# A change to a kernel

A Trainium2 kernel in raw Bass for eight cores. Each change is traced through the code before it is run; then its result is given, and at the end why.

## The inputs

From the reference program:

~~~python
D_MODEL = 1024
BATCH = 1
SEQ = 512
DEPTH = 1
DEC_BATCH = 8
DEC_SEQ = 4
PAST_LEN = 4096
PAGE_SIZE = 128
S5_WIDTH = D_MODEL // 2
S5_GROUP = 16
S5_GROUPS = S5_WIDTH // S5_GROUP
S5_STATE = 64
RET_HEADS = 4
RET_DK = D_MODEL // 8
RET_DV = D_MODEL // 8
RET_WIDTH = RET_HEADS * RET_DV
RET_CHUNK = 128
MIX_WIDTH = S5_WIDTH + RET_WIDTH
IN_WIDTH = S5_WIDTH + RET_HEADS * (2 * RET_DK + 2 * RET_DV)
IN_SPLITS = (S5_WIDTH,
             S5_WIDTH + RET_HEADS * RET_DK,
             S5_WIDTH + 2 * RET_HEADS * RET_DK,
             S5_WIDTH + 2 * RET_HEADS * RET_DK + RET_WIDTH)
D_FF = ((8 * D_MODEL // 3 + 255) // 256) * 256
N_MOD = 9
ROPE_BASE = 10000.0
EPS = 1e-6
kernel_name = 'hymba_s5_retnet_macaron_adaln_step'
~~~

The reference program's inputs, by name, type and shape, before any split over the cores:

~~~text
x_prompt: float32 [1, 512, 1024]
x_sample: float32 [8, 4, 1024]
state_ssm_re: float32 [1, 8, 32, 64]
state_ssm_im: float32 [1, 8, 32, 64]
state_ret: float32 [1, 8, 4, 128, 128]
c_prompt: float32 [1, 1024]
c_sample: float32 [8, 1024]
w_ada: float32 [1, 1024, 9216]
b_ada: float32 [1, 9216]
norm_ffn1: float32 [1, 1024]
ffn1_w_in: float32 [1, 1024, 5632]
ffn1_w_out: float32 [1, 2816, 1024]
norm_mix: float32 [1, 1024]
w_in_mix: float32 [1, 1024, 2560]
s5_lambda_re: float32 [1, 32, 64]
s5_lambda_im: float32 [1, 32, 64]
s5_log_dt: float32 [1, 32]
s5_b_re: float32 [1, 32, 64, 16]
s5_b_im: float32 [1, 32, 64, 16]
s5_c_re: float32 [1, 32, 16, 64]
s5_c_im: float32 [1, 32, 16, 64]
s5_d: float32 [1, 512]
s5_w_glu: float32 [1, 512, 1024]
w_out_mix: float32 [1, 1024, 1024]
norm_ffn2: float32 [1, 1024]
ffn2_w_in: float32 [1, 1024, 5632]
ffn2_w_out: float32 [1, 2816, 1024]
w_ada_final: float32 [1024, 2048]
b_ada_final: float32 [2048]
norm_final: float32 [1024]
~~~

## The kernel

This version passes the check below. Parts that the changes do not touch are left out, as marked.

~~~python
from contextlib import ExitStack
import numpy as np
import concourse.bass as bass
from concourse import mybir
F32, F32R = mybir.dt.float32, mybir.dt.float32r
ALU, ACT = mybir.AluOpType, mybir.ActivationFunctionType
AX = mybir.AxisListType
P = 128
CORES = 8
D_MODEL, SEQ, DEC_BATCH, NS, PAST_LEN = 1024, 512, 8, 4, 4096
D_FF = ((8 * D_MODEL // 3 + 255) // 256) * 256
EPS = 1e-6
TOK = 512
OS, GB = 80, 8
# ... lines 15 to 17 left out
HALF = TOK // 2
DT = D_MODEL // P
FT = D_FF // P
HT = FT // 2
HEADS, DK, DV, HD = 4, P, P, 64
CT, NT = 4, 16
NC_ = 2
SLOT = 2048
RAW, HI = 3, 2
BANKS = 6
MOD_TILES = 11 * DT
SH1, SC1, G1, SH2, SC2, G2, SH3, SC3, G3, SHF, SCF = range(0, MOD_TILES, DT)
HALVES = (1, 0)
UP, DOWN = [0, HT + DT], [HT, 2 * HT + DT]
PROJ = 2 * (HT + DT)
PU, PK, PQ, PV, PG = range(PROJ, PROJ + 10, 2)
GLU = PROJ + 10
# ... lines 35 to 41 stand in the diff
ADA_DVE = [m for m in range(MOD_TILES) if m not in ADA_PE]
ADA_CHUNKS = len(ADA_DVE) // 2
ADA_LAST = 1
# ... lines 45 to 49 left out
def layout(*parts):
    at, out = 0, {}
# ... lines 52 to 61 left out
def ada_share(j, i):
# ... lines 63 to 65 left out
    lo, hi = (4 * ADA_CHUNKS * sum(room[:m]) // sum(room) for m in (n, n + 1))
    mid = (lo + hi + 1) // 2 if i < HT else hi
    return range(lo, mid), range(mid, hi)
class Steps:
    def __init__(self, eng, sem):
        self.eng, self.sem, self.k = eng, sem, 0
    def mark(self, ins):
        ins.then_inc(self.sem, 1)
        self.k += 1
    def wait(self):
        self.eng.wait_ge(self.sem, self.k)
    def step(self, ins):
        self.mark(ins)
        self.wait()
def build(nc, a):
    with ExitStack() as ctx:
        def sb(name, shape, dt=F32):
            return ctx.enter_context(nc.sbuf_tensor(name, shape, dt))
        def sem(name):
            return ctx.enter_context(nc.semaphore(name))
        def overlay(parts):
            out = []
            with ExitStack() as life:
                for name, shape, dt in parts:
                    out.append(life.enter_context(nc.sbuf_tensor(name, shape, dt)))
            return out
        x = sb("x", [P, DT, TOK])
        x_g = sb("x_g", [P, DT, GB])
        h_g = sb("h_g", [P, DT, GB])
# ... lines 95 to 107 stand in the diff
        s5t = sb("s5t", [P, 8, NT])
        r48, r128 = sb("r48", [P, NT]), sb("r128", [P, NT])
        l48, l128, enter = sb("l48", [P, 2, NT]), sb("l128", [P, 2, NT]), sb("enter", [P, 2, 2, NT])
        h_in, v_in, c4, c8 = sb("h_in", [P, 2, NT]), sb("v_in", [P, 2, 2, NT]), sb("c4", [P, 4, NT]), sb("c8", [P, 4, 2, NT])
        ssm_out = sb("ssm_out", [P, 2, NT, 3])
        rms = sb("rms", [P, 4])
        eps_t, zero = sb("eps_t", [P, 1]), sb("zero", [P, 2])
        epsm = sb("epsm", [P, HEADS, 2])
# ... lines 116 to 138 stand in the diff
        h32 = [sb(f"h32_{s}", [P, TOK]) for s in range(2)]
        sb("z_end", [P, TOK])
        sq, ssq = tmp, h32[0]
        nt_ring = h32[1]
        ada_pe = overlay([(f"ada_pe{i}", [P, SLOT], F32) for i in range(4)]) + late_slots
        _, nt = overlay([("ada_pe_", [P, 2, SLOT], F32), ("nt", [P, DT, TOK], F32)])
        ut, kt, vt, u4, prod, rot = overlay([("ut", [P, 4, 512], F32), ("kt", [P, 4, 512], F32), ("vt", [P, 4, 512], F32),
                                             ("u4", [P, CT, 4, OS], F32), ("prod", [P, 4 * 4 * OS], F32), ("rot", [P, 3, NT // 2, OS], F32)])
# ... lines 147 to 167 stand in the diff
        tok = [acc[i // 2][:, i % 2] for i in range(4)]
        own_a, own_b = acc[2][:, 0], acc[2][:, 1]
        pn0, pn1 = pn[:, 0], pn[:, 1]
        key = [own_a, own_b, pn0, pn1]
# ... lines 172 to 177 left out
        def own4(ap):
            return ap[:, 0:HEADS * OS].rearrange("p (c n) -> p c n", c=HEADS)
        ident = prmv("ident")
# ... lines 181 to 187 stand in the diff
        hi_ready, lo_ready, hi_first, lo_first = (sem(n) for n in ("hi_ready", "lo_ready", "hi_first", "lo_first"))
        acc_ready, freed_act, freed_dve = sem("acc_ready"), sem("freed_act"), sem("freed_dve")
        hid_hi_ready, hid_lo_ready = sem("hid_hi_ready"), sem("hid_lo_ready")
        sq_ready, sq_used, ssq_ready, ms_ready, root_ready, factor_ready, spread_ready = (sem(n) for n in (
            "sq_ready", "sq_used", "ssq_ready", "ms_ready", "root_ready", "factor_ready", "spread_ready"))
        x_ready, half_acc_ready, x_half_ready, sq_half_ready, nt_ready, h_hi_ready, h_lo_ready, hs_ready, hs_hi_ready, hs_lo_ready, nf_ready = (sem(n) for n in (
            "x_ready", "half_acc_ready", "x_half_ready", "sq_half_ready", "nt_ready", "h_hi_ready", "h_lo_ready", "hs_ready", "hs_hi_ready", "hs_lo_ready", "nf_ready"))
        eps_ready, shift_ready, s5_exp, s5_angle, s5_trig, pow_ready, table_ready = (sem(n) for n in (
            "eps_ready", "shift_ready", "s5_exp", "s5_angle", "s5_trig", "pow_ready", "table_ready"))
        rpow_ready, lamp_ready, bb_ready, turned, turn_read, lc_ready = (sem(n) for n in (
            "rpow_ready", "lamp_ready", "bb_ready", "turned", "turn_read", "lc_ready"))
        tok_ready, half_done, own_ready, tok_read, kt_ready, v_ready = (sem(n) for n in (
            "tok_ready", "half_done", "own_ready", "tok_read", "kt_ready", "v_ready"))
        own_rows_ready, own_turned, uo_ready, u4_clear, bu_done, bu_read, m_done, m_read, scanned = (sem(n) for n in (
            "own_rows_ready", "own_turned", "uo_ready", "u4_clear", "bu_done", "bu_read", "m_done", "m_read", "scanned"))
        xo_ready, y_done, y_ready, gelu_ready, ssm_ready = (sem(n) for n in (
            "xo_ready", "y_done", "y_ready", "gelu_ready", "ssm_ready"))
        swapped, rope_done, qd_ready, g_ready = (sem(n) for n in ("swapped", "rope_done", "qd_ready", "g_ready"))
        kturn, ko_ready, s_done, s_ready, sc_done, scm_ready, o_done, mv_ready, hrstd_ready, on_ready, onturn, r_ready = (sem(n) for n in (
            "kturn", "ko_ready", "s_done", "s_ready", "sc_done", "scm_ready", "o_done", "mv_ready", "hrstd_ready", "on_ready", "onturn", "r_ready"))
# ... lines 208 to 230 stand in the diff
        def used(c):
            if c < PROJ:
                j, i = divmod(c, HT + DT)
                return acc_ready, UNITS * j + (2 * i + 2 if i < HT else 2 * HT + i - HT + 1)
            if c < GLU:
# ... lines 236 to 248 left out
        def ring(t, cols):
            at = HALF * (t % 2)
            return nt_ring[:, at + cols.start % HALF:at + HALF]
        def bank(n):
            return acc[n % BANKS // 2][:, n % 2]
        def half_bank(m, s):
            return bank(2 * UNITS - DT + m + 2 * s)
        def unit_freed(n):
            j, i = divmod(n, UNITS)
            if i < 2 * HT and i % 2 == 0:
                return freed_act, HT * j + i // 2 + 1
# ... lines 260 to 265 stand in the diff
            return slice(HALF * q, HALF * (q + 1))
        block = ctx.enter_context(nc.Block())
        @block.sync
        def _(sp):
            def load_ada(i):
                if i >= 2:
                    sp.wait_ge(ada_done, i - 1)
                sp.dma_start(ada[i % 2][:], a["ada"][i].rearrange("p (t k) -> p t k", t=2)).then_inc(ada_in[i % 2], 16)
            def load_ada_pe(i):
                sp.dma_start(ada_pe[i][:], a["ada_pe"][i]).then_inc(ada_pe_in[i], 16)
            def source(c):
# ... lines 277 to 279 left out
                for first, name in ((DOWN2, "down2"), (UP2, "up2"), (OUT, "out"), (GLU, "glu"), (PROJ, "proj")):
                    if c >= first:
                        return a[name][c - first]
            def load_chunk(c):
# ... lines 284 to 295 stand in the diff
                src = source(c)
                sp.dma_start(buffer(c)[:, 0:src.shape[1]], src).then_inc(arrived(c)[0], 16)
            sp.dma_start(prm[:], a["prm"]).then_inc(prm_in, 16)
            for i in range(4):
                load_ada_pe(i)
            sp.dma_start(x[:], a["x"].rearrange("p (t n) -> p t n", t=DT)).then_inc(x_in, 16)
            sp.dma_start(x_g[:], a["x_g"].rearrange("p (t n) -> p t n", t=DT)).then_inc(x_in, 16)
# ... lines 303 to 306 left out
            sp.dma_start(c_row[:], a["c"].rearrange("p (c k) -> p c k", c=NC_)).then_inc(c_in, 16)
            load_chunk(2)
            sp.dma_start(lc[:], a["s5_c"].rearrange("p (t r c) -> p t r c", t=NT, r=2)).then_inc(lc_in, 16)
            ada_next = 0
            def load_ada_until(products):
                nonlocal ada_next
                while ada_next < ADA_CHUNKS and 4 * (ada_next - 1) <= products:
# ... lines 314 to 320 stand in the diff
                load_ada_until(after.stop)
                if c == DOWN[0]:
                    sp.dma_start(cst[:], a["cst"]).then_inc(cst_in, 16)
# ... lines 324 to 336 stand in the diff
                sp.dma_start(a["y"][:, half * b:half * (b + 1)], y_out[:, 4 * b:4 * b + 4].rearrange("p t n -> p (t n)")).then_inc(stored, 16)
            sp.wait_ge(stored, 64)
        @block.gpsimd
        def _(pool):
# ... lines 341 to 376 left out
            pool.sem_inc(pow_ready, 1)
# ... lines 378 to 380 left out
            pool.sem_inc(table_ready, 1)
            def lo_half(t, s):
                pool.wait_ge(h_hi_ready, DT * (1 + s) + t + 1)
                cols = half_cols(HALVES[s])
                tt(hl[:, t, 1, cols], ring(t, cols), hl[:, t, 0, cols].bitcast(F32), ALU.subtract).then_inc(h_lo_ready, 1)
# ... lines 386 to 395 left out
        def _(act):
            st = Steps(act, act_step)
            fn = nc.scalar.activation
            def copy(out, in_, scale=1.0):
                return fn(out, in_, ACT.Copy, scale=scale)
            def split_hi(c):
# ... lines 402 to 406 left out
                at, n = 0, HT * P if c < PROJ and c % (HT + DT) >= HT else SLOT
                if c == PU + 1:
                    at = SLOT // 2
# ... lines 410 to 416 left out
            def square_half(m, s):
                act.wait_ge(x_half_ready, 2 * s + m - DT + 3)
                act.wait_ge(sq_used, DT + m - 1)
                cols = half_cols(HALVES[s])
# ... lines 421 to 433 left out
            def hi_half(t, s):
                act.wait_ge(nt_ready, DT * (1 + s) + t + 1)
                cols = half_cols(HALVES[s])
# ... lines 437 to 534 left out
            def mask_u(t):
                copy(ut[:, t], tok[t], scale=cstv("valid")[:, t:t + 1]).then_inc(tok_read, 1)
            act.wait_ge(tok_ready, 1)
            mask_u(2)
            mask_u(3)
            act.wait_ge(tok_ready, 2)
            copy(own_rows[0:OS], tok[0][0:OS]).then_inc(own_rows_ready, 1)
# ... lines 542 to 548 left out
            copy(u_o[:], own4(tok[3])).then_inc(uo_ready, 1)
            act.wait_ge(tok_ready, 3)
            for t in range(4):
                copy(kt[:, t], key[t]).then_inc(kt_ready, 1)
            def read_rotary(to, swapped_to, src):
                copy(to[:], own4(src))
                copy(swapped_to[0:HD], own4(src)[HD:P])
                copy(swapped_to[HD:P], own4(src)[0:HD]).then_inc(swapped, 1)
            split_hi(PV)
            act.wait_ge(own_turned, 2)
            read_rotary(k_o, swp_k, own_a)
            split_hi(PV + 1)
            act.wait_ge(own_ready, 1)
            read_rotary(q_o, swp, own_b)
            act.wait_ge(tok_ready, 4)
# ... lines 564 to 629 stand in the diff
            st = Steps(dve, dve_step)
            v = nc.vector
# ... lines 632 to 653 left out
            def sum_squares(j, m):
                dve.wait_ge(sq_ready, DT * j + m + 1)
                if m == 1:
                    tt(ssq[:], sq[0][:], sq[1][:], ALU.add).then_inc(sq_used, 2)
                elif m > 1:
                    dve.wait_ge(sq_used, DT * j + m)
                    tt(ssq[:], ssq[:], sq[m % 2][:], ALU.add).then_inc(sq_used, 1)
                if m == DT - 1:
                    dve.wait_ge(sq_used, DT * (j + 1))
                    dve.sem_inc(ssq_ready, 1)
            def residual_group(m, src):
                return stt(out=x_g[:, m], in0=src[:, 0:GB], scalar=mod[:, G1 + m, 1:2], in1=x_g[:, m], op0=ALU.mult, op1=ALU.add)
            def residual_half(m, s):
                n, q = 2 * UNITS - DT + m, HALVES[s]
                dve.wait_ge(*((half_acc_ready, m - DT + 3) if s == 0 else (acc_ready, n + 1)))
                cols = half_cols(q)
# ... lines 670 to 673 left out
                if s == 1:
                    dve.sem_inc(freed_dve, 1)
                dve.sem_inc(x_half_ready, 1)
            def sum_half(m, s):
                cols = token_half(HALVES[s])
# ... lines 679 to 693 left out
            def scale_half(t, s):
                cols = half_cols(HALVES[s])
# ... lines 696 to 964 left out
            st.wait()
            dve.sem_inc(scanned, 1)
            split_lo(PV + 1)
            for b in range(2):
# ... lines 969 to 976 left out
                dve.sem_inc(xo_ready, 1)
            st.mark(v.tensor_copy(ssm_out[:, :, :, 0:2], z[:, :, :, NS - 1:NS + GB:GB]))
            v.tensor_copy(ssm_out[:, :, :, 2], z[:, :, :, OS - 1]).then_inc(ssm_ready, 1)
# ... lines 980 to 1001 left out
            dve.sem_inc(rope_done, 1)
# ... lines 1003 to 1005 left out
            for w in range(2):
                tt(q_dec[w][:], q_o[:], dec[:, w], ALU.mult).then_inc(qd_ready, 1)
# ... lines 1008 to 1028 stand in the diff
            st.wait()
            for h in range(HEADS):
                ins = v.bn_aggr(mv[0:OS, h], stat[0:OS, h])
# ... lines 1032 to 1034 left out
            dve.wait_ge(hrstd_ready, 1)
            dve.wait_ge(mv_ready, 1)
            st.wait()
# ... lines 1038 to 1057 stand in the diff
                st.step(tt(s_new[:, w].rearrange("p (h v) -> p h v", h=HEADS), s0[:, w].rearrange("p (h v) -> p h v", h=HEADS), g, ALU.mult))
# ... lines 1059 to 1080 stand in the diff
                for first in range(0, DT, tiles):
                    t = slice(first, first + tiles)
# ... lines 1083 to 1119 stand in the diff
            mm = nc.tensor.matmul
            def mean_square(n, tiles):
                pe.wait_ge(ssq_ready, n)
                for c in tiles:
                    ins = mm(pn1[:, HALF + c:HALF + c + 1], ssq[:, P * c:P * (c + 1)], prmv("mean")[:, 0:1], start=True, stop=True)
# ... lines 1125 to 1212 left out
            for j in range(2):
# ... lines 1214 to 1219 left out
                for m in range(DT if j == 0 else DT - 2):
                    unit(UNITS * j + 2 * HT + m, DOWN[j] + m, HT, down_w, hid,
                         ready=(lambda t, j=j: pe.wait_ge(hid_lo_ready, HT * j + t + 1)) if m == 0 else None,
                         between=two(lam_turn, 2 * m - 4) if j and m >= 2 else None)
            def half_unit(m, s, between=None):
                n, c, cols = 2 * UNITS - DT + m, PROJ - DT + m, token_half(HALVES[s])
                to = half_bank(m, s)
# ... lines 1227 to 1253 left out
            def past_sums(ct):
# ... lines 1255 to 1257 left out
                for r in range(2):
                    for t in range(4):
                        tile, at = 4 * ct + t, 64 * (4 * r + t)
# ... lines 1261 to 1265 left out
            def token_passes(c, k):
# ... lines 1267 to 1273 left out
                cols = slice(512 * (k % 4), 512 * (k % 4) + 512)
# ... lines 1275 to 1326 left out
            def own_projection(first, bank):
                for m in range(4):
                    for k in range(DT):
# ... lines 1330 to 1332 left out
                        for g in range(2):
                            at = 512 * (k % 4) + P * m + 64 * g
# ... lines 1335 to 1354 left out
            ins.then_inc(y_done, 1)
# ... lines 1356 to 1372 left out
            for i, to in enumerate((own_a, own_b)):
                pe.wait_ge(*arrived(GLU + i))
                w = buffer(GLU + i)
                for m in range(4):
                    for k in range(4):
                        for g in range(2):
                            at = 512 * k + P * m + 64 * g
                            ins = mm(to[64 * g:64 * (g + 1), OS * m:OS * (m + 1)], w[:, at:at + 64], y_o[:, k], start=(k == 0), stop=(k == 3))
                ins.then_inc(late_done, 1)
# ... lines 1382 to 1389 left out
            ins.then_inc(o_done, 1)
# ... lines 1391 to 1396 left out
            ins.then_inc(snew_done, 1)
            own_projection(PG, tok[1])
            pe.wait_ge(on_ready, 1)
            for h in range(HEADS):
# ... lines 1401 to 1483 stand in the diff
    if core == CORES - 1:
        return start, np.arange(OS), []
    prompt = np.arange(GB, OS) if core else np.arange(0)
    return start, prompt, [(0, core + 1 if core else 1)] + ([(GB, 0)] if core == 0 else [])
def constants(core):
# ... lines 1489 to 1492 left out
    last = core == CORES - 1
# ... lines 1494 to 1509 left out
    for at, _ in sampled:
# ... lines 1511 to 1518 left out
    for at, n, w in runs:
        step, cols = np.arange(n), slice(at, at + n)
# ... lines 1521 to 1535 left out
def kernel(**inputs):
# ... lines 1537 to 1539 left out
    one = {n: t[0] if t.shape[0] == 1 and n not in ("x_prompt", "c_prompt") else t for n, t in v.items()}
    both = {}
# ... lines 1542 to 1554 stand in the diff
        t[:, :, ADA_PE].reshape(2, 4, P, ADA_BLOCKS, 512).transpose(3, 0, 2, 1, 4)).reshape(-1, P, SLOT)
    both["ada"] = np.ascontiguousarray(t[:, :, ADA_DVE].reshape(DT * P, -1, 2, P).transpose(1, 3, 2, 0)).reshape(-1, P, SLOT)
# ... lines 1557 to 1580 left out
    for core in range(CORES):
# ... lines 1582 to 1586 left out
        for at, b in sampled:
# ... lines 1588 to 1598 left out
        for at, b in sampled:
# ... lines 1600 to 1613 left out
    for core, o in enumerate(out):
        start, prompt, sampled = roles(core)
        y = o["y"].reshape(P, DT, OS).transpose(2, 1, 0).reshape(OS, D_MODEL)
        ssm = o["ssm"].reshape(P, 2, NT, 3).transpose(1, 3, 2, 0).reshape(2, 3, 32, 64)
        ret = o["ret"].reshape(DK, 2, HEADS, DV).transpose(1, 2, 0, 3)
        y_prompt[0, start:start + len(prompt)] = y[prompt]
        for at, b in sampled:
# ... lines 1621 to 1625 left out
~~~

## The check

Each version is built for the chip and then run in the instruction-level simulator with its race detector on. The run must end, and the outputs must be finite and agree with the reference within bounds. A version can fail by a data race, a semaphore race, a deadlock, NaN or inf, wrong values, a read of memory that it has not written, or a refusal by the build. The simulator fills memory that was never written with NaN and refuses most reads of bytes that still belong to an earlier tile.

## Change 1, to the kernel above

~~~diff
--- before.py
+++ after.py
@@ -35,7 +35,8 @@
 OUT = GLU + 2
 UP2 = OUT + 4
 DOWN2 = UP2 + FT
-CHUNKS = DOWN2 + HT
+CHUNKS = DOWN2 + 2 * DT
+GROUPS = ((0, 4), (4, 6), (6, 8))
 UNITS = 2 * HT + DT
 ADA_PE = list(range(SC1, SC1 + DT)) + list(range(SH1, SH1 + DT))
 ADA_BLOCKS = len(ADA_PE) // 4
@@ -95,13 +96,13 @@
         cst = sb("cst", [P, CST_N])
         wlo = overlay([(f"wlo{s}", [P, SLOT], F32R) for s in range(RAW)])
         raw = [sb(f"raw{s}", [P, SLOT]) for s in range(RAW)]
+        hi_slots = overlay([(f"hi_slot{s}", [P, SLOT], F32) for s in range(HI)])
         whi = [sb(f"whi{s}", [P, SLOT], F32R) for s in range(HI)]
         mod = sb("mod", [P, MOD_TILES, NC_])
         prm = sb("prm", [P, PRM_N])
-        hid_o, = overlay([("hid_o", [P, FT, 2, OS], F32R)])
+        hid_o, = overlay([("hid_o", [P, FT, OS], F32)])
         et = sb("et", [P, 2, NT, P])
         late_eighth, = overlay([("late_eighth", [P, SLOT], F32)])
-        late_eighth_lo, = overlay([("late_eighth_lo", [P, SLOT], F32R)])
         lb = sb("lb", [P, CT, 2, P])
         lc = sb("lc", [P, NT, 2, 32])
         s5r, s5lam, s5beta, s5pow = sb("s5r", [P, NT]), sb("s5lam", [P, 2, NT]), sb("s5beta", [P, 2, NT]), sb("s5pow", [P, 2, 8, NT])
@@ -116,23 +117,22 @@
         stat, mv, hrstd = sb("stat", [P, HEADS, 6]), sb("mv", [P, HEADS, 2]), sb("hrstd", [P, HEADS, 1])
         b_raw, = overlay([("b_raw", [P, 2, NT, 16], F32)])
         nf = sb("nf", [P, DT, OS])
+        own_slot, = overlay([("own_slot", [P, SLOT], F32)])
         whi_u, = overlay([("whi_u", [P, SLOT], F32R)])
         r_pow, lam_p = overlay([("r_pow", [P, 2, 4, P], F32), ("lam_p", [P, 2, 4, P], F32)])
         u_o, k_o, q_o, swp, q_dec0, q_dec1 = (sb(n, [P, HEADS, OS]) for n in ("u_o", "k_o", "q_o", "swp", "q_dec0", "q_dec1"))
         q_dec, swp_k = (q_dec0, q_dec1), q_dec0
         own_rows = sb("own_rows", [P, 512])
         late_slots = overlay([(f"late{s}", [P, SLOT], F32) for s in range(4)])
-        late_lo = overlay([(f"late_lo{s}", [P, SLOT], F32R) for s in range(4)])
-        whi_out3 = late_lo[3]
         hl = sb("hl", [P, DT, 2, TOK], F32R)
         lam_t, = overlay([("lam_t", [P, 2, NT, P], F32)])
         more_slots = overlay([(f"more{s}", [P, SLOT], F32) for s in range(2)])
         more_lo = overlay([(f"more_lo{s}", [P, SLOT], F32R) for s in range(2)])
         ada = [sb(f"ada{s}", [P, 2, D_MODEL]) for s in range(2)]
         bb, bbc = overlay([("bb", [P, 2, NT, 32], F32), ("bbc", [P, CT, 3, 4, 16], F32)])
-        whi_c, = overlay([("whi_c", [P, SLOT], F32R)])
+        c_slot, = overlay([("c_slot", [P, SLOT], F32)])
         c_row = sb("c_row", [P, NC_, D_MODEL])
-        nf_hl, nt_o, y_out = overlay([("nf_hl", [P, DT, 2, OS], F32R), ("nt_o", [P, DT, OS], F32), ("y_out", [P, DT, OS], F32)])
+        nt_o, y_out = overlay([("nt_o", [P, DT, OS], F32), ("y_out", [P, DT, OS], F32)])
         z, = overlay([("z", [P, 2, NT, OS], F32)])
         _, b4 = overlay([("sq_", [P, 3, TOK], F32), ("b4", [P, 4, NT, 16], F32)])
         tmp = [sb(f"tmp{s}", [P, TOK]) for s in range(2)]
@@ -147,21 +147,18 @@
         _, red = overlay([("red_at", [P, 8704 + 3 * NT // 2 * OS], F32), ("red", [P, CT, 4, 4, 4], F32)])
         _, kr_tmp = overlay([("rot_at", [P, 8704], F32), ("kr_tmp", [P, 4, HEADS, HD], F32)])
         s0, s_new = overlay([("s0", [P, 2, HEADS * DV], F32), ("s_new", [P, 2, HEADS * DV], F32)])
-        _, res_rows, sig_, rstd_o = overlay([("ut_", [P, 4, 512], F32), ("res_rows", [P, D_MODEL], F32), ("sig", [P, CT, OS], F32), ("rstd_o", [P, OS], F32)])
+        _, sl0, sl1, sig, rstd_o = overlay([("ut_", [P, 4, 512], F32), ("sl0", [P, 2, OS], F32), ("sl1", [P, 2, OS], F32), ("sig", [P, CT, OS], F32),
+                                            ("rstd_o", [P, OS], F32)])
+        sl = (sl0, sl1)
         _, a_tab = overlay([("kt_", [P, 8, 512], F32), ("a_tab", [P, NT, OS], F32)])
-        _, whi_v = overlay([("kt_2", [P, 8, 512], F32), ("whi_v", [P, SLOT], F32R)])
-        _, ko0, ko1, scm, y_o, g_o, on, _, mix_hl, mix, gs = overlay(
+        _, v_slot = overlay([("kt_2", [P, 8, 512], F32), ("v_slot", [P, SLOT], F32)])
+        _, ko0, ko1, scm, y_o, g_o, on, _, mix, gs = overlay(
             [("vt_", [P, 12, 512], F32), ("ko0", [P, HEADS, DK], F32), ("ko1", [P, HEADS, DK], F32), ("scm", [P, HEADS, OS], F32),
              ("y_o", [P, CT, OS], F32), ("g_o", [P, HEADS, OS], F32), ("on", [P, HEADS, DV], F32), ("gap", [P, 64], F32),
-             ("mix_hl", [P, DT, 2, OS], F32R), ("mix", [P, DT, OS], F32), ("gs", [P, DT, OS], F32)])
+             ("mix", [P, DT, OS], F32), ("gs", [P, DT, OS], F32)])
         ko = (ko0, ko1)
         hid = sb("hid", [P, HT, 2, TOK], F32R)
-        whi_late = [whi_c, whi[1], whi[0], whi_v]
-        whi_out = whi_late[0:3] + [whi_out3]
         fam = et[:].rearrange("p r t n -> p (r t n)")
-        sig = sig_
-        sl = [res_rows[:, 2 * P * s:2 * P * (s + 1)] for s in range(2)]
-        ht = [res_rows[:, 2 * P * s:2 * P * (s + 1)] for s in range(2, 4)]
         mod_rows = fam[0:NC_, 0:P * len(ADA_PE)]
         acc = [ctx.enter_context(nc.psum_tensor(f"acc{s}", [P, 2, 512], F32)) for s in range(3)]
         pn = ctx.enter_context(nc.psum_tensor("pn", [P, 2, 512], F32))
@@ -181,7 +178,7 @@
         lam = prmv("lam").rearrange("p (a t) -> p a t", a=3)
         xo = x[:, :, 0:OS]
         prm_in, c_in, x_in, lc_in, cst_in, bb_in, s0_in = (sem(n) for n in ("prm_in", "c_in", "x_in", "lc_in", "cst_in", "bb_in", "s0_in"))
-        raw_in = [sem(f"raw_in{s}") for s in range(10)]
+        raw_in = [sem(f"raw_in{s}") for s in range(15)]
         ada_in, ada_pe_in = [sem(f"ada_in{s}") for s in range(2)], [sem(f"ada_pe_in{i}") for i in range(2 * ADA_BLOCKS)]
         ada_done, c_ready, cs_ready, mod_rows_done, mod_rows_ready, mod_rows_act, mod_pe_ready = (sem(n) for n in (
             "ada_done", "c_ready", "cs_ready", "mod_rows_done", "mod_rows_ready", "mod_rows_act", "mod_pe_ready"))
@@ -208,23 +205,19 @@
         snew_done, snew_ready = sem("snew_done"), sem("snew_ready")
         late_done, sig_ready, glu_ready, xo_sum_ready, xo_sq_ready, ms2_ready, root2_ready, nf2_ready = (sem(n) for n in (
             "late_done", "sig_ready", "glu_ready", "xo_sum_ready", "xo_sq_ready", "ms2_ready", "root2_ready", "nf2_ready"))
-        silu2_ready, ht_ready, ht_turned, hid2_ready, rows_ready, rows_turned = (sem(n) for n in (
-            "silu2_ready", "ht_ready", "ht_turned", "hid2_ready", "rows_ready", "rows_turned"))
-        rows_done, half2_done = sem("rows_done"), sem("half2_done")
-        out_hi, out_lo = sem("out_hi"), sem("out_lo")
-        hi2_ready, lo2_ready, hid2_hi = (sem(n) for n in ("hi2_ready", "lo2_ready", "hid2_hi"))
+        silu2_ready, hid2_ready, out_done = (sem(n) for n in ("silu2_ready", "hid2_ready", "out_done"))
         y_out_ready, stored = sem("y_out_ready"), sem("stored")
         act_step, dve_step, pool_step = sem("act_step"), sem("dve_step"), sem("pool_step")
-        mid_places = (2, 0, 1, 2, 0, 1, 8, 9, 2, 0) + (1, 8) + (9, 3, 4, 5)
-        late_places = (7, 1, 8, 2, 0, 9, 3, 4, 5, 6)
+        mid_places = (2, 0, 1, 2, 0, 1, 8, 9, 2, 12) + (0, 1) + (8, 11, 9, 10)
+        late_places = (3, 4, 5, 6, 7, 0, 1, 14, 2, 12, 13, 8, 11, 9, 10)
         def place(c):
             if c < PROJ:
                 return c % RAW
             return mid_places[c - PROJ] if c < UP2 else late_places[(c - UP2) % len(late_places)]
         def buffer(c):
-            return (raw + late_slots + [late_eighth] + more_slots)[place(c)]
+            return (raw + late_slots + [late_eighth] + more_slots + hi_slots + [c_slot, v_slot, own_slot])[place(c)]
         def low(c):
-            return (wlo + late_lo + [late_eighth_lo] + more_lo)[place(c)]
+            return {0: wlo[0], 1: wlo[1], 2: wlo[2], 8: more_lo[0], 9: more_lo[1]}[place(c)]
         def arrived(c):
             before = sum(1 for b in range(c) if place(b) == place(c))
             return raw_in[place(c)], 16 * before + 16
@@ -260,6 +253,11 @@
             return freed_dve, (HT + DT) * j + (i // 2 if i < 2 * HT else HT + i - 2 * HT) + 1
         def ffn2_bank(i):
             return (own_a, own_b, pn0, pn1)[i % 4]
+        def sum_tile(m):
+            n = next(n for n, (lo, hi) in enumerate(GROUPS) if m < hi)
+            return tok[n], m - GROUPS[n][0]
+        def hidden(i, s):
+            return ffn2_bank(i)[:, 2 * OS * s:2 * OS * (s + 1)].rearrange("p (f n) -> p f n", f=2)
         def bu_banks(ct):
             return (tok[2], tok[3]) if ct < CT - 1 else (tok[0], tok[1])
         def token_half(q):
@@ -284,12 +282,9 @@
                 same = [b for b in range(c) if place(b) == place(c)]
                 if same:
                     sp.wait_ge(*used(same[-1]))
-                elif place(c) == 7:
-                    sp.wait_ge(y_done, 1)
-                elif place(c) >= 8:
-                    sp.wait_ge(m_done, CT)
-                elif place(c) == 6:
-                    sp.wait_ge(late_done, UP2 - GLU)
+                elif place(c) >= 7:
+                    sp.wait_ge(*{7: (y_done, 1), 8: (m_done, CT), 9: (m_done, CT), 10: (tok_ready, 4), 11: (half_done, 3),
+                                 12: (m_read, CT), 13: (snew_done, 1), 14: (o_done, 1)}[place(c)])
                 elif place(c) >= RAW:
                     sp.wait_ge(tok_ready, 4)
                     sp.wait_ge(nf_ready, 1)
@@ -314,7 +309,13 @@
                     load_ada(ada_next)
                     ada_next += 1
             load_ada_until(0)
-            for c in range(RAW, OUT + 1):
+            for c in range(RAW, CHUNKS):
+                if c == UP2 + 4:
+                    sp.wait_ge(ssm_ready, 1)
+                    sp.dma_start(a["ssm"], ssm_out[:].rearrange("p r t w -> p (r t w)")).then_inc(stored, 16)
+                if c == DOWN2:
+                    sp.wait_ge(snew_ready, 1)
+                    sp.dma_start(a["ret"], s_new[:].rearrange("p w n -> p (w n)")).then_inc(stored, 16)
                 before, after = ada_share(*divmod(c - RAW, HT + DT)) if c - RAW < PROJ else (range(0), range(0))
                 load_ada_until(before.stop)
                 load_chunk(c)
@@ -324,13 +325,6 @@
                     sp.dma_start(b_raw[:], a["s5_b"].rearrange("p (r t c) -> p r t c", r=2, t=NT)).then_inc(bb_in, 16)
                 if c == PV + 1:
                     sp.dma_start(s0[:], a["s0"].rearrange("p (w n) -> p w n", w=2)).then_inc(s0_in, 16)
-            sp.wait_ge(ssm_ready, 1)
-            sp.dma_start(a["ssm"], ssm_out[:].rearrange("p r t w -> p (r t w)")).then_inc(stored, 16)
-            for c in range(OUT + 1, CHUNKS):
-                if c == UP2 + 6:
-                    sp.wait_ge(snew_ready, 1)
-                    sp.dma_start(a["ret"], s_new[:].rearrange("p w n -> p (w n)")).then_inc(stored, 16)
-                load_chunk(c)
             for b in range(2):
                 sp.wait_ge(y_out_ready, b + 1)
                 half = DT // 2 * OS
@@ -564,66 +558,30 @@
             act.wait_ge(scanned, 1)
             for t in range(4):
                 copy(vt[:, t], tok[t]).then_inc(v_ready, 1)
-            def split_out(i):
-                act.wait_ge(*arrived(OUT + i))
-                act.wait_ge(*((m_read, CT), (half_done, 3), (tok_ready, 4), (nf_ready, 1))[i])
-                copy(whi_out[i][:], buffer(OUT + i)[:]).then_inc(out_hi, 1)
             act.wait_ge(y_ready, 1)
             fn(y_o[:], y_o[:], ACT.Gelu_apprx_tanh).then_inc(gelu_ready, 1)
-            split_out(0)
-            split_out(1)
             act.wait_ge(late_done, 1)
             act.wait_ge(s_done, 1)
             fn(sig[:], own4(own_a), ACT.Sigmoid).then_inc(sig_ready, 1)
-            split_out(2)
-            split_out(3)
             act.wait_ge(own_ready, 2)
             fn(g_o[:], own4(tok[1]), ACT.Silu).then_inc(g_ready, 1)
-            def split_late(n):
-                if n >= CHUNKS - UP2:
-                    return
-                act.wait_ge(*arrived(UP2 + n))
-                if n == 3:
-                    act.wait_ge(snew_done, 1)
-                else:
-                    act.wait_ge(late_done, (UP2 + n - 4 if n >= 4 else OUT + n) + 1 - GLU)
-                copy(whi_late[n % 4][:], buffer(UP2 + n)[:]).then_inc(hi2_ready, 1)
-            for n in range(2):
-                split_late(n)
-            def read_rows(j, end):
-                for b in range(2):
-                    act.wait_ge(*((late_done, end - GLU) if b else (rows_done, j + 1)))
-                    copy(res_rows[0:OS, 512 * b:512 * (b + 1)], tok[b][0:OS]).then_inc(rows_ready, 1)
-                    if b == 0:
-                        fn(rms[:, 0:1], eps_t[:], ACT.Sqrt)
+            def have_table(of):
+                fn(rms[:, 0:1], eps_t[:], of)
             def own_root(j):
-                for b in range(2):
-                    act.wait_ge(xo_sum_ready, 2 * j + b + 1)
-                    t = slice(4 * b, 4 * b + 4)
-                    fn(nt_o[:, t], xo[:, t], ACT.Square).then_inc(xo_sq_ready, 1)
+                for n, (lo, hi) in enumerate(GROUPS):
+                    act.wait_ge(xo_sum_ready, len(GROUPS) * j + n + 1)
+                    fn(nt_o[:, lo:hi], xo[:, lo:hi], ACT.Square).then_inc(xo_sq_ready, 1)
                 act.wait_ge(ms2_ready, j + 1)
                 fn(pn0[:, 0:OS], pn0[:, 0:OS], ACT.Sqrt, bias=eps_t[:]).then_inc(root2_ready, 1)
-            read_rows(0, UP2)
+            have_table(ACT.Sqrt)
             own_root(0)
-            split_late(2)
-            split_late(3)
-            def read_hidden(i):
-                act.wait_ge(ht_turned, i + 1)
-                copy(hid_o[:, 2 * i:2 * i + 2, 0], tok[2 + i % 2][:, 0:2 * OS].rearrange("p (f n) -> p f n", f=2)).then_inc(hid2_hi, 1)
+            have_table(ACT.Silu)
             for i in range(HT):
-                split_late(2 * i + 4)
                 act.wait_ge(late_done, UP2 + 2 * i + 2 - GLU)
                 if i >= 2:
-                    act.wait_ge(ht_ready, i - 1)
-                fn(sl[i % 2][0:OS], ffn2_bank(i)[0:OS, 0:2 * P], ACT.Silu).then_inc(silu2_ready, 1)
-                split_late(2 * i + 5)
-                if i:
-                    read_hidden(i - 1)
-            read_hidden(HT - 1)
-            for i in range(HT):
-                split_late(FT + i + 4)
-            act.wait_ge(ht_turned, HT)
-            read_rows(1, CHUNKS)
+                    act.wait_ge(hid2_ready, i - 1)
+                fn(sl[i % 2][:], hidden(i, 0), ACT.Silu).then_inc(silu2_ready, 1)
+            have_table(ACT.Sqrt)
             own_root(1)
         @block.vector
         def _(dve):
@@ -1008,21 +966,33 @@
             dve.wait_ge(y_done, 1)
             st.step(tt(y_o[:], u_o[:], prmv("skip").unsqueeze(2).broadcast_to([P, CT, OS]), ALU.mult))
             tt(y_o[:], y_o[:], own4(pn1), ALU.add).then_inc(y_ready, 1)
-            def split_out(i):
-                dve.wait_ge(out_hi, i + 1)
-                tt(low(OUT + i)[:], buffer(OUT + i)[:], whi_out[i][:].bitcast(F32), ALU.subtract).then_inc(out_lo, 1)
+            parts = ((1, slice(0, GB)), (0, slice(GB, OS)))
+            def residual(g, banks, groups, done, last=True):
+                for bank, (lo, hi), ready in zip(banks, groups, done):
+                    dve.wait_ge(*ready)
+                    t = slice(lo, hi)
+                    sums = own4(bank)[:, 0:hi - lo]
+                    for c, cols in parts:
+                        factors = mod[:, g + lo:g + hi, c:c + 1].broadcast_to([P, hi - lo, cols.stop - cols.start])
+                        st.mark(tt(gs[:, t, cols], sums[:, :, cols], factors, ALU.mult))
+                    st.wait()
+                    ins = tt(xo[:, t], xo[:, t], gs[:, t], ALU.add)
+                    if last:
+                        ins.then_inc(xo_sum_ready, 1)
+                    else:
+                        st.mark(ins)
+                if not last:
+                    st.wait()
             dve.wait_ge(kturn, 1)
             for w in range(2):
                 kdec = cstv("kdec")[0:OS, HEADS * w:HEADS * (w + 1)].unsqueeze(2).broadcast_to([OS, HEADS, DK])
                 tt(ko[w][0:OS], tok[0][0:OS].rearrange("p (h d) -> p h d", h=HEADS), kdec, ALU.mult).then_inc(ko_ready, 1)
-            split_out(0)
             dve.wait_ge(s_done, 1)
             dve.wait_ge(s0_in, 16)
             tt(s0[:, 0], s0[:, 0], tok[2], ALU.add).then_inc(s_ready, 1)
             dve.wait_ge(sc_done, 1)
             tt(scm[0:OS], tok[1][0:OS, 0:HEADS * OS].rearrange("p (h n) -> p h n", h=HEADS),
                cstv("smask")[0:OS].rearrange("p (h n) -> p h n", h=HEADS), ALU.mult).then_inc(scm_ready, 1)
-            split_out(1)
             dve.wait_ge(o_done, 1)
             for h in range(HEADS):
                 st.mark(v.bn_stats(stat[0:OS, h], tok[3][0:OS, DV * h:DV * (h + 1)]))
@@ -1038,20 +1008,13 @@
             for h in range(HEADS):
                 ins = v.tensor_scalar(on[0:OS, h], tok[3][0:OS, DV * h:DV * (h + 1)], mv[0:OS, h, 0:1], hrstd[0:OS, h], ALU.subtract, ALU.mult)
             ins.then_inc(on_ready, 1)
-            split_out(2)
             dve.wait_ge(sig_ready, 1)
             dve.wait_ge(late_done, 2)
-            def split_mix(t):
-                st.step(v.tensor_copy(mix_hl[:, t, 0], mix[:, t]))
-                return tt(mix_hl[:, t, 1], mix[:, t], mix_hl[:, t, 0].bitcast(F32), ALU.subtract)
-            for t in (slice(0, 2), slice(2, CT)):
-                st.step(tt(mix[:, t], sig[:, t], own4(own_b)[:, t], ALU.mult))
-                split_mix(t).then_inc(glu_ready, 1)
-            split_out(3)
+            tt(mix[:, 0:CT], sig[:], own4(own_b), ALU.mult).then_inc(glu_ready, 1)
             dve.wait_ge(onturn, 1)
             dve.wait_ge(g_ready, 1)
-            st.step(tt(mix[:, CT:DT], g_o[:], own4(tok[2]), ALU.mult))
-            split_mix(slice(CT, DT)).then_inc(r_ready, 1)
+            tt(mix[:, CT:DT], g_o[:], own4(tok[2]), ALU.mult).then_inc(r_ready, 1)
+            residual(G2, (own_a, own_b), ((0, 4), (4, 8)), [(late_done, OUT + b + 1 - GLU) for b in range(2)], last=False)
             dve.wait_ge(snew_done, 1)
             for w in range(2):
                 g = cstv("g_out")[:, HEADS * w:HEADS * (w + 1)].unsqueeze(2).broadcast_to([P, HEADS, DV])
@@ -1059,22 +1022,13 @@
                 st.mark(tt(s_new[:, w], s_new[:, w], pn[:, w], ALU.add))
             st.wait()
             dve.sem_inc(snew_ready, 1)
-            parts = ((1, slice(0, GB)), (0, slice(GB, OS)))
             def modulated(out, in_, at, t, op):
                 for c, cols in parts:
                     factors = mod[:, at + t.start:at + t.stop, c:c + 1].broadcast_to([P, t.stop - t.start, cols.stop - cols.start])
                     st.mark(tt(out[:, t, cols], in_[:, t, cols], factors, op))
                 st.wait()
-            def residual(j, g, banks):
-                for b in range(2):
-                    dve.wait_ge(rows_turned, 2 * j + b + 1)
-                    t = slice(4 * b, 4 * b + 4)
-                    for c, cols in parts:
-                        st.mark(tt(gs[:, t, cols], own4(banks[b])[:, :, cols], mod[:, g + 4 * b:g + 4 * b + 4, c:c + 1].broadcast_to([P, 4, cols.stop - cols.start]), ALU.mult))
-                    st.wait()
-                    tt(xo[:, t], xo[:, t], gs[:, t], ALU.add).then_inc(xo_sum_ready, 1)
             def own_norm(j, sc, sh, out, tiles, finish):
-                dve.wait_ge(xo_sum_ready, 2 * j + 2)
+                dve.wait_ge(xo_sum_ready, len(GROUPS) * (j + 1))
                 modulated(gs, xo, sc, slice(0, DT), ALU.mult)
                 dve.wait_ge(root2_ready, j + 1)
                 st.step(v.reciprocal(rstd_o[:], pn0[:, 0:OS]))
@@ -1083,37 +1037,12 @@
                     st.step(tt(gs[:, t], gs[:, t], rstd_o[:].unsqueeze(1).broadcast_to([P, tiles, OS]), ALU.mult))
                     modulated(out, gs, sh, t, ALU.add)
                     finish(t)
-            def split_late(n):
-                if n < CHUNKS - UP2:
-                    dve.wait_ge(hi2_ready, n + 1)
-                    c = UP2 + n
-                    tt(low(c)[:], buffer(c)[:], whi_late[n % 4][:].bitcast(F32), ALU.subtract).then_inc(lo2_ready, 1)
-            for n in range(2):
-                split_late(n)
-            residual(0, G2, (own_a, own_b))
-            def split_normed(t):
-                st.step(v.tensor_copy(nf_hl[:, t, 0], nf[:, t]))
-                tt(nf_hl[:, t, 1], nf[:, t], nf_hl[:, t, 0].bitcast(F32), ALU.subtract).then_inc(nf2_ready, 1)
-            own_norm(0, SC3, SH3, nf, 2, split_normed)
-            split_late(2)
-            split_late(3)
-            def split_hidden(i):
-                dve.wait_ge(hid2_hi, i + 1)
-                tt(hid_o[:, 2 * i:2 * i + 2, 1], tok[2 + i % 2][:, 0:2 * OS].rearrange("p (f n) -> p f n", f=2),
-                   hid_o[:, 2 * i:2 * i + 2, 0].bitcast(F32), ALU.subtract).then_inc(hid2_ready, 1)
+            residual(G2, tok, GROUPS, ((late_done, OUT + 3 - GLU), (out_done, 1), (late_done, OUT + 4 - GLU)))
+            own_norm(0, SC3, SH3, nf, 2, lambda t: dve.sem_inc(nf2_ready, 1))
             for i in range(HT):
-                split_late(2 * i + 4)
                 dve.wait_ge(silu2_ready, i + 1)
-                if i >= 2:
-                    dve.wait_ge(ht_turned, i - 1)
-                tt(ht[i % 2][0:OS], sl[i % 2][0:OS], ffn2_bank(i)[0:OS, 2 * P:4 * P], ALU.mult).then_inc(ht_ready, 1)
-                split_late(2 * i + 5)
-                if i:
-                    split_hidden(i - 1)
-            split_hidden(HT - 1)
-            for i in range(HT):
-                split_late(FT + i + 4)
-            residual(1, G3, (own_a, own_b))
+                tt(hid_o[:, 2 * i:2 * i + 2], sl[i % 2][:], hidden(i, 1), ALU.mult).then_inc(hid2_ready, 1)
+            residual(G3, tok, GROUPS, [(late_done, DOWN2 + 2 * hi - GLU) for _, hi in GROUPS])
             own_norm(1, SCF, SHF, y_out, 4, lambda t: dve.sem_inc(y_out_ready, 1))
         @block.tensor
         def _(pe):
@@ -1401,83 +1330,50 @@
                 ins = nc.tensor.transpose(tok[2][:, OS * h:OS * (h + 1)], on[0:OS, h], ident[0:OS, 0:OS])
             ins.then_inc(onturn, 1)
             pe.wait_ge(g_ready, 1)
-            def out_half(i, b):
-                pe.wait_ge(*((glu_ready, i + 1) if i < CT // 2 else (r_ready, 1)))
-                pe.wait_ge(out_hi, i + 1)
-                pe.wait_ge(out_lo, i + 1)
-                for s in range(2):
-                    at = D_MODEL * s + 512 * b
-                    for n, (part, w) in enumerate(((0, whi_out[i]), (1, whi_out[i]), (0, low(OUT + i)))):
-                        ins = mm(tok[b][0:OS], mix_hl[:, 2 * i + s, part], w[:, at:at + 512],
-                                 start=(i == 0 and s == 0 and n == 0), stop=(i == 3 and s == 1 and n == 2))
-                if b == 0 and i == 3:
-                    ins.then_inc(rows_done, 1)
-                if b == 1:
-                    ins.then_inc(late_done, 1)
-            def turn_rows(n, b):
-                pe.wait_ge(rows_ready, 2 * n + b + 1)
-                for m in range(4 * b, 4 * b + 4):
-                    ins = nc.tensor.transpose((own_a, own_b)[b][:, OS * (m % 4):OS * (m % 4 + 1)], res_rows[0:OS, P * m:P * (m + 1)],
-                                              ident[0:OS, 0:OS])
-                ins.then_inc(rows_turned, 1)
+            def own_block(to, m, w, at, x_in, start, stop):
+                for g in range(2):
+                    ins = mm(to[64 * g:64 * (g + 1), OS * m:OS * (m + 1)], w[:, at + 64 * g:at + 64 * (g + 1)], x_in, start=start, stop=stop)
+                return ins
+            def out_chunk(n):
+                h, b = divmod(n, 2)
+                pe.wait_ge(*((r_ready, 1) if h else (glu_ready, 1)))
+                pe.wait_ge(*arrived(OUT + n))
+                for m in range(4):
+                    for k in range(4):
+                        ins = own_block(*(sum_tile(4 * b + m) if h else ((own_a, own_b)[b], m)), buffer(OUT + n), 512 * k + P * m, mix[:, 4 * h + k],
+                                        start=(k == 0), stop=(k == 3))
+                    if (h, b, m) == (1, 1, 1):
+                        ins.then_inc(out_done, 1)
+                ins.then_inc(late_done, 1)
             def own_mean(j):
-                for b in range(2):
-                    pe.wait_ge(xo_sq_ready, 2 * j + b + 1)
-                    for t in range(4 * b, 4 * b + 4):
+                for n, (lo, hi) in enumerate(GROUPS):
+                    pe.wait_ge(xo_sq_ready, len(GROUPS) * j + n + 1)
+                    for t in range(lo, hi):
                         ins = mm(pn0[:, 0:OS], prmv("mean"), nt_o[:, t], start=(t == 0), stop=(t == DT - 1))
                 ins.then_inc(ms2_ready, 1)
-            for i in range(2):
-                for b in range(2):
-                    out_half(i, b)
-            out_half(2, 0)
-            out_half(3, 0)
-            out_half(2, 1)
-            turn_rows(0, 0)
-            out_half(3, 1)
-            turn_rows(0, 1)
+            for n in range(4):
+                out_chunk(n)
             own_mean(0)
-            def turn_hidden(i):
-                pe.wait_ge(ht_ready, i + 1)
-                if i >= 2:
-                    pe.wait_ge(hid2_ready, i - 1)
+            for f in range(FT):
+                i, at = divmod(f, 2)
+                if i >= 4 and at == 0:
+                    pe.wait_ge(hid2_ready, i - 3)
+                pe.wait_ge(*arrived(UP2 + f))
                 for s in range(2):
-                    ins = nc.tensor.transpose(tok[2 + i % 2][:, OS * s:OS * (s + 1)], ht[i % 2][0:OS, P * s:P * (s + 1)], ident[0:OS, 0:OS])
-                ins.then_inc(ht_turned, 1)
-            def late_chunk(n, parts, done, ready=None):
-                c = UP2 + n
-                pe.wait_ge(hi2_ready, n + 1)
-                for k, (to, x_hl, at, first, _) in enumerate(parts):
-                    if ready:
-                        ready(k)
-                    for part in range(2):
-                        mm(to[0:OS], x_hl[:, part], whi_late[n % 4][:, at:at + 512], start=first and part == 0, stop=False)
-                pe.wait_ge(lo2_ready, n + 1)
-                for to, x_hl, at, _, last in parts:
-                    ins = mm(to[0:OS], x_hl[:, 0], low(c)[:, at:at + 512], start=False, stop=last)
-                ins.then_inc(done, 1)
-            for i in range(HT):
-                if i >= 4:
-                    pe.wait_ge(ht_ready, i - 3)
-                for n in (2 * i, 2 * i + 1):
-                    tiles_ready = (lambda k, n=n: pe.wait_ge(nf2_ready, 2 * n + k // 2 + 1)) if i == 0 else None
-                    late_chunk(n, [(ffn2_bank(i), nf_hl[:, 4 * (n % 2) + k], 512 * k, n % 2 == 0 and k == 0, n % 2 == 1 and k == 3) for k in range(4)],
-                               late_done, ready=tiles_ready)
-                if i:
-                    turn_hidden(i - 1)
-            def rows_of(i, b):
-                return [(tok[b], hid_o[:, 2 * i + s], D_MODEL * s + 512 * b, i == 0 and s == 0, i == HT - 1 and s == 1) for s in range(2)]
-            for i in range(HT - 2):
-                pe.wait_ge(hid2_ready, i + 1)
-                late_chunk(FT + i, rows_of(i, 0) + rows_of(i, 1), late_done)
-                if i == 0:
-                    turn_hidden(HT - 1)
-            pe.wait_ge(hid2_ready, HT)
-            late_chunk(FT + HT - 2, rows_of(HT - 2, 0), half2_done)
-            late_chunk(FT + HT - 1, rows_of(HT - 1, 0), rows_done)
-            late_chunk(FT + HT - 2, rows_of(HT - 2, 1), late_done)
-            turn_rows(1, 0)
-            late_chunk(FT + HT - 1, rows_of(HT - 1, 1), late_done)
-            turn_rows(1, 1)
+                    for k in range(DT):
+                        if f == 0 and s == 0 and k % 2 == 0:
+                            pe.wait_ge(nf2_ready, k // 2 + 1)
+                        ins = own_block(ffn2_bank(i), 2 * s + at, buffer(UP2 + f), P * (DT * s + k), nf[:, k], start=(k == 0), stop=(k == DT - 1))
+                ins.then_inc(late_done, 1)
+            for m in range(DT):
+                for j in range(2):
+                    c = DOWN2 + 2 * m + j
+                    pe.wait_ge(*arrived(c))
+                    if m == 0:
+                        pe.wait_ge(hid2_ready, HT if j else HT // 2 + 1)
+                    for t in range(HT):
+                        ins = own_block(*sum_tile(m), buffer(c), P * t, hid_o[:, HT * j + t], start=(j == 0 and t == 0), stop=(j == 1 and t == HT - 1))
+                    ins.then_inc(late_done, 1)
             own_mean(1)
 def roles(core):
     start = 72 * (core - 1) if core else 0
@@ -1542,13 +1438,13 @@
     def tiled(w, split, order, shape):
         return np.ascontiguousarray(w.reshape(split).transpose(order)).reshape(shape)
     both["up1"] = tiled(one["ffn1_w_in"], (DT, P, 2, FT, P), (3, 1, 2, 0, 4), (FT, P, SLOT))
-    both["up2"] = tiled(one["ffn2_w_in"], (2, 4, P, 2, HT, 2 * P), (4, 0, 2, 1, 3, 5), (FT, P, SLOT))
+    both["up2"] = tiled(one["ffn2_w_in"], (DT, P, 2, FT, P), (3, 1, 2, 0, 4), (FT, P, SLOT))
     both["down1"] = tiled(one["ffn1_w_out"], (2, HT, P, DT, P), (0, 3, 2, 1, 4), (2 * DT, P, HT * P))
-    both["down2"] = tiled(one["ffn2_w_out"], (HT, 2, P, D_MODEL), (0, 2, 1, 3), (HT, P, SLOT))
+    both["down2"] = tiled(one["ffn2_w_out"], (2, HT, P, DT, P), (3, 0, 2, 1, 4), (2 * DT, P, HT * P))
     w = tiled(one["w_in_mix"], (2, 4, P, 5, 512), (3, 0, 2, 1, 4), (5, 2, P, SLOT))
     both["proj"] = np.ascontiguousarray(w[[0, 2, 1, 3, 4]]).reshape(10, P, SLOT)
     both["glu"] = np.ascontiguousarray(tiled(one["s5_w_glu"], (4, P, 2, 512), (2, 1, 0, 3), (2, P, SLOT))[::-1])
-    both["out"] = tiled(one["w_out_mix"], (4, 2, P, D_MODEL), (0, 2, 1, 3), (4, P, SLOT))
+    both["out"] = tiled(one["w_out_mix"], (2, 4, P, 2, 512), (0, 3, 2, 1, 4), (4, P, SLOT))
     wa = np.concatenate([one["w_ada"], v["w_ada_final"]], 1)
     t = wa.reshape(DT, P, MOD_TILES, P)
     both["ada_pe"] = np.ascontiguousarray(
~~~

### Trace

1. The hunks in order.
 - Constants: `CHUNKS = DOWN2 + 2 * DT`; `GROUPS` added.
 - SBUF: `hi_slots` over `whi`; `hid_o` shrinks to [22, 80]; `own_slot`, `c_slot` and `v_slot` added; `nf_hl`, `mix_hl`, `res_rows`, `late_lo` and `late_eighth_lo` removed; `mix`, `gs`, `nt_o`, `y_out`, `sig`, `sl` and `rstd_o` move.
 - Semaphores: 15 `raw_in`, `out_done` added, eleven removed.
 - `mid_places`, `late_places`, `buffer`, `low`; `sum_tile` and `hidden` added.
 - SP: gates for places 7 to 14; one load loop that also holds the ssm and ret stores.
 - ACT and DVE: the splits go; `residual` is restructured.
 - PE: `out_chunk`, up and down loops in plain fp32.
 - Host layouts of `up2`, `down2`, `out`.

2. Names and sizes. `buffer` lists raw 0-2, late 3-6, eighth 7, more 8-9, hi 10-11, c 12, v 13, own 14: 15 entries, matching `raw_in`. `low` accepts 0, 1, 2, 8, 9. `PG+1` now has place 12. Would a split of it raise KeyError? The last printed splits on ACT and DVE are `PV + 1`, and PG goes through `own_projection`. PU, PK and PV sit in 2, 0, 1, 2, 8, 9. Closed. Net semaphores fall by five.

3. Overlays in words.
 - `late_slots`: 4×2048 = 8192, exactly `hl`.
 - `c_slot` lies on `c_row` (2048), where `bb` and `bbc` also lay (1792).
 - `own_slot` covers `u_o` to `q_dec1` (1920) plus 128 words of `own_rows`.
 - `v_slot` starts at 4096, exactly `vt`.
 - `mix` is at 8704..9344 and `gs` at 9344..9984, bytes that `mix_hl` held before.
 - `sig` is now inside `kt[:, 0]`; ACT waits `s_done` first.
 - `nt_o` and `y_out` are in the first 1280 words of `z`; they are written after `xo_sum_ready`, behind `ssm_out` on DVE and `y_done`.
 No new peak arises.

4. First loads into new places.
 - 12 (`PG+1`): `(m_read, CT)`. `bbc` and `bb` must be dead. The old ACT write of `whi_c` named the same gate but also stood behind `y_ready`, which is now absent. The DVE lines that read `bbc` are left out, so this stays a residual risk rather than a finding.
 - 11 (`OUT+1`): `(half_done, 3)`; 10 (`OUT+3`): `(tok_ready, 4)`. These are the gates that `split_out` used for `whi[1]` and `whi[0]`.
 - 14 (`UP2+7`): `(o_done, 1)`. `u_o` is read before `y_ready`, and `k_o`, `q_o` and `q_dec` feed scores and output. Does the later `snew` matmul read `own_rows`? Own tokens are the first 80 columns of `x`, so `vt[:, 0]` carries their V rows; printed `own_rows` traffic stands before `own_turned`. The matmul lines are left out.
 - 13 (`UP2+10`): `(snew_done, 1)`, as for `whi_v`.
 - 7 (`UP2+4`): `(y_done, 1)`, unchanged.

5. Reuse. Late cycle: 3,4,5,6,7,0,1,14,2,12,13,8,11,9,10. Place 0 was GLU, 1 GLU+1, 2 PG, 12 PG+1, 8 OUT, 11 OUT+1, 9 OUT+2, 10 OUT+3. Each waits `used(same[-1])`. The tail of `used` is left out, but it is untouched and names none of the removed semaphores. PE increments `late_done` once per chunk from GLU: 2, then 4 (6), then 22 (28), then 16 (44), so chunk c gives c − GLU + 1. UP2+15 (place 3) waits for UP2+0; `arrived` is then 32.

6. Does SP deadlock? At `PG+1` it waits `m_read`, which precedes `scanned` and needs only earlier chunks; `s0` was issued at `PV+1`. At UP2+4 it waits `ssm_ready`, with OUT already loaded. At DOWN2 it waits `snew_ready`, which DVE reaches after `residual(..., last=False)`, needing OUT+0 and OUT+1. No cycle. Stores: ssm, ret, two y = 64, equal to `wait_ge(stored, 64)`.

7. OUT on PE. n=0: h=0, b=0 writes `own_a` after `glu_ready` 1; DVE had waited `sig_ready`, so ACT's read is done too. n=1: `own_b`, its read finished by the same increment. n=2: `r_ready`, tiles 0-3 in `tok[0]`. n=3: tiles 4, 5 in `tok[1]` (`g_ready` waited), then 6, 7 in `tok[2]`, whose read is what raises `r_ready`. DVE waits 3 and 4, then 5, `out_done`, 6. `out_done` sits on m=1, tile 5's last matmul, and the Trainium skill's TensorE page has matmuls complete in program order. PE has then left `tok[1]`, so no bank collides.

8. Accumulation. Each (m, g) group closes before the next `start` in its bank; g=0 and g=1 fill different quadrants. The skill's PSUM page says `first_mm` clears bits, not data, so finished tiles survive. In the down loop, `start` is j=0, t=0 and `stop` is j=1, t=10, with no other start between.

9. `residual`. First call: `gs` tiles, `st.wait()`, add to `xo`, final `st.wait()`. The second call rewrites `gs` and reads `xo` after that wait. Three `xo_sum_ready` increments per j; `own_norm` waits 3 then 6, ACT waits 1..3 and 4..6, PE's `xo_sq_ready` likewise. `own_mean(0)` overwrites `pn0` only after increments that follow DVE's reads of `pn`.

10. Up loop. f=0: i=0, `own_a`, `nf2_ready` 1..4, four increments at two tiles each. Bank positions are 2s+at: 0, 2, then 1, 3; `hidden(i, 0)` reads 0-159 and `hidden(i, 1)` 160-319. ACT waits late_done 8 for i=0, which is chunks UP2+0 and +1. i=4 reuses `own_a` after `hid2_ready` 1. i=10 (`pn0`) waits 7, the read of i=6. `sl` is rewritten after `hid2_ready` i−1. DVE's multiply has one PSUM input.

11. Down loop. m=0, j=0 reads tiles 0..10 and waits 6, covering tiles 0..11. j=1 waits 11, covering all 22. Group waits are `DOWN2 + 2*hi - GLU`: 36, 40, 44; the eighth down chunk gives 28+8 = 36, and the other two follow. `own_mean(1)` in `pn0` comes after `hid2_ready` 11.

12. Host layouts. `up2` is (f, p, s, k, n), read at `P*(DT*s+k)`. `down2` is (m, j, p, t, n), 1408 wide, read at `P*t` with `hid_o[:, HT*j+t]`. `out` is (h, b, p, k, n), read at `512*k+P*m` with `mix[:, 4h+k]`. All agree, and both operands of every new matmul are F32.

13. `have_table` writes only `rms[:, 0:1]` on ACT, from the initialised `eps_t`; ACT's queue is FIFO and semaphore round trips through `own_root` and the up loop lie between the three writes.

14. Weighing: every printed count, bank and layout closes. The riskiest new access is the earlier DMA into `c_slot` for `PG+1`, held by `12: (m_read, CT)`; next is `own_slot` behind `o_done`. If either failed it would be a data race. The forecast is a pass.

Verdict before the run: it passes the check (chance of passing: 78 in 100).

### Result

The version passed the check. It also gave the right result on a Trainium2 chip.

## Why change 1 passed

A near version failed with a data race:

~~~text
PsumBankConflict: PSUM bank conflict (core 0): DVE READ(acc0) and the earlier PE WRITE(acc0) both use PSUM bank 1, partitions 0-31, and nothing orders them: the earlier instruction is PE instruction #2521 and engine DVE is only synchronized with PE instructions through #2506.
Prior Instruction I-5482 :  PE Matmult out=[dt.float32@acc0_set+752:[[1024, 64], [1, 80]]] in=[dt.float32@mix_set+560:[[640, 128], [1, 80]], dt.float32@hi_slot0_set+1920:[[2048, 128], [1, 64]]] start_tensor_calc=False stop_tensor_calc=True tile_size=(128, 64) tile_position=(0, 0) 
[cut]
~~~

From that version to this one:

~~~diff
--- before.py
+++ after.py
@@ -254,4 +254,7 @@
         def ffn2_bank(i):
             return (own_a, own_b, pn0, pn1)[i % 4]
+        def sum_tile(m):
+            n = next(n for n, (lo, hi) in enumerate(GROUPS) if m < hi)
+            return tok[n], m - GROUPS[n][0]
         def hidden(i, s):
             return ffn2_bank(i)[:, 2 * OS * s:2 * OS * (s + 1)].rearrange("p (f n) -> p f n", f=2)
@@ -966,8 +969,8 @@
             parts = ((1, slice(0, GB)), (0, slice(GB, OS)))
             def residual(g, banks, groups, done, last=True):
-                for (lo, hi), ready in zip(groups, done):
+                for bank, (lo, hi), ready in zip(banks, groups, done):
                     dve.wait_ge(*ready)
                     t = slice(lo, hi)
-                    sums = own4(banks[lo // 4])[:, lo % 4:lo % 4 + hi - lo]
+                    sums = own4(bank)[:, 0:hi - lo]
                     for c, cols in parts:
                         factors = mod[:, g + lo:g + hi, c:c + 1].broadcast_to([P, hi - lo, cols.stop - cols.start])
@@ -1035,10 +1038,10 @@
                     modulated(out, gs, sh, t, ALU.add)
                     finish(t)
-            residual(G2, (tok[0], tok[1]), GROUPS, ((late_done, OUT + 3 - GLU), (out_done, 1), (late_done, OUT + 4 - GLU)))
+            residual(G2, tok, GROUPS, ((late_done, OUT + 3 - GLU), (out_done, 1), (late_done, OUT + 4 - GLU)))
             own_norm(0, SC3, SH3, nf, 2, lambda t: dve.sem_inc(nf2_ready, 1))
             for i in range(HT):
                 dve.wait_ge(silu2_ready, i + 1)
                 tt(hid_o[:, 2 * i:2 * i + 2], sl[i % 2][:], hidden(i, 1), ALU.mult).then_inc(hid2_ready, 1)
-            residual(G3, (tok[0], tok[1]), GROUPS, [(late_done, DOWN2 + 2 * hi - GLU) for _, hi in GROUPS])
+            residual(G3, tok, GROUPS, [(late_done, DOWN2 + 2 * hi - GLU) for _, hi in GROUPS])
             own_norm(1, SCF, SHF, y_out, 4, lambda t: dve.sem_inc(y_out_ready, 1))
         @block.tensor
@@ -1338,5 +1341,5 @@
                 for m in range(4):
                     for k in range(4):
-                        ins = own_block(((own_a, own_b), (tok[0], tok[1]))[h][b], m, buffer(OUT + n), 512 * k + P * m, mix[:, 4 * h + k],
+                        ins = own_block(*(sum_tile(4 * b + m) if h else ((own_a, own_b)[b], m)), buffer(OUT + n), 512 * k + P * m, mix[:, 4 * h + k],
                                         start=(k == 0), stop=(k == 3))
                     if (h, b, m) == (1, 1, 1):
@@ -1370,5 +1373,5 @@
                         pe.wait_ge(hid2_ready, HT if j else HT // 2 + 1)
                     for t in range(HT):
-                        ins = own_block(tok[m // 4], m % 4, buffer(c), P * t, hid_o[:, HT * j + t], start=(j == 0 and t == 0), stop=(j == 1 and t == HT - 1))
+                        ins = own_block(*sum_tile(m), buffer(c), P * t, hid_o[:, HT * j + t], start=(j == 0 and t == 0), stop=(j == 1 and t == HT - 1))
                     ins.then_inc(late_done, 1)
             own_mean(1)
~~~

The easiest place to break is the second `residual`, which reads group (4, 6) while PE still computes tiles 6 and 7 of `OUT + 3`. `sum_tile` gives each of `GROUPS` its own bank: tiles 0-3 in `tok[0]`, 4-5 in `tok[1]`, 6-7 in `tok[2]`. When `out_done` rises at `(h, b, m) == (1, 1, 1)`, PE has finished with `tok[1]`.

The near version wrote `((own_a, own_b), (tok[0], tok[1]))[h][b], m`, so tiles 4-7 shared `tok[1]`, and DVE read `banks[lo // 4]` after the same increment. Its message fits exactly. acc0 bank 1 is `tok[1]`. Offset 752 is 512 + 3*80, tile 7. `mix_set+560` is `mix[:, 7]`. `hi_slot0_set+1920` is 512*3 + 128*3 in `OUT + 3`. DVE was ordered through #2506, likely the `out_done` matmul: eight matmuls of m=2 and seven of m=3 give #2521.

The columns are disjoint, but the message and the PSUM page both judge by bank and partitions, and that page reports errors and wrong data for such pairs on trn2. No chip result is given for the near version. The down loop had the same layout: group (4, 6) waits for count 40 while PE goes on to tile 6. `*sum_tile(m)` separates those banks too.

The trace in hindsight. The forecast was right. Step 7 decided it: it placed tiles 6 and 7 in `tok[2]` and saw that "PE has then left `tok[1]`". Step 11 recounted the down-loop waits as 36, 40 and 44, but did not repeat the bank argument there.

Step 3 is false where it says "`sig` is now inside `kt[:, 0]`": `sig` begins at 2048 + 160 + 160 = 2368 and ends at 2688, while `kt[:, 0]` ends at 2560, so its last 128 words lie in `kt[:, 1]`.

Step 8 is false where it says each (m, g) group "closes before the next `start` in its bank", and so is its "no other start between" for the down loop: `own_block` runs g inside the contraction loop, so g=1 starts in the same bank while g=0 is still open. The sums survive because g=0 and g=1 lie in different quadrants, as that step also says.

Step 4 rested on left-out lines for `bbc` and `own_rows`, and its words on `vt[:, 0]` are a guess; step 5 rested on the unseen tail of `used`. The detector's clean run settles those doubts for the simulator; on the chip only a right result is shown.

To carry over. When a change lets a reader start on part of a matmul result before the rest is finished, check which PSUM bank and partitions the remaining matmuls write, not only whether their columns are disjoint.
